# A change to a kernel

A Trainium2 kernel in raw Bass. Each change is traced through the code before it is run; then its result is given, and at the end why.

## The inputs

From the reference program:

~~~python
D_MODEL = 1024
BATCH = 1
SEQ = 1024
DEPTH = 1
DEC_BATCH = 8
DEC_SEQ = 16
PAST_LEN = 256
CHUNK = 64
N_HEADS_A = 16
HEAD_DIM = 64
D_ATT = N_HEADS_A * HEAD_DIM
D_RNN = D_MODEL
N_RNN_BLOCKS = 16
RNN_BLOCK = D_RNN // N_RNN_BLOCKS
CONV_WIDTH = 4
RGLRU_C = 8.0
N_GROUPS = 4
EXPERTS_PER_GROUP = 8
N_EXPERTS = N_GROUPS * EXPERTS_PER_GROUP
TOP_K = 2
D_EXPERT = 512
Q_BLOCK = 128
MOE_BLOCK = 128
FORGET_BIAS_INIT = 2.0
EPS = 1e-6
D_IN = 3 * D_ATT + N_HEADS_A + 2 * D_RNN
SPLITS = [D_ATT, 2 * D_ATT, 3 * D_ATT, 3 * D_ATT + N_HEADS_A, 3 * D_ATT + N_HEADS_A + D_RNN]
kernel_name = 'fox_rglru_hmoe_stream_step'
~~~

The reference program's inputs, by name, type and shape:

~~~text
x_prompt: float32 [1, 1024, 1024]
x_sample: float32 [8, 16, 1024]
cache_k: float32 [1, 8, 256, 16, 64]
cache_v: float32 [1, 8, 256, 16, 64]
cache_logf: float32 [1, 8, 256, 16]
state_conv: float32 [1, 8, 3, 1024]
state_h: float32 [1, 8, 1024]
c_prompt: float32 [1, 1024]
c_sample: float32 [8, 1024]
w_mod: float32 [1, 1024, 6144]
b_mod: float32 [1, 6144]
norm1: float32 [1, 1024]
w_in: float32 [1, 1024, 5136]
b_f: float32 [1, 16]
conv_w: float32 [1, 4, 1024]
conv_b: float32 [1, 1024]
w_r: float32 [1, 16, 64, 64]
b_r: float32 [1, 1024]
w_i: float32 [1, 16, 64, 64]
b_i: float32 [1, 1024]
rglru_lambda: float32 [1, 1024]
w_gate: float32 [1, 1024, 2048]
b_gate: float32 [1, 2048]
w_pa: float32 [1, 1024, 1024]
w_pb: float32 [1, 1024, 1024]
w_out: float32 [1, 1024, 1024]
norm2: float32 [1, 1024]
w_rg: float32 [1, 1024, 4]
b_rg: float32 [1, 4]
w_re: float32 [1, 1024, 32]
b_re: float32 [1, 32]
w1: float32 [1, 32, 1024, 512]
w3: float32 [1, 32, 1024, 512]
w2: float32 [1, 32, 512, 1024]
norm_f: float32 [1024]
~~~

## The kernel

This version passes the check below. Parts that the changes do not touch are left out, as marked.

~~~python
from contextlib import ExitStack
import concourse.bass as bass
from concourse import mybir
from concourse.alu_op_type import AluOpType as ALU
F32 = mybir.dt.float32
I32 = mybir.dt.int32
U32 = mybir.dt.uint32
F32R = mybir.dt.float32r
ACT = mybir.ActivationFunctionType
AX_X = mybir.AxisListType.X
P = 128
D = 1024
CH = D // P
SEQ = 1024
DB, DS = 8, 16
SMP = DB * DS
TOK = SEQ + SMP
NT = TOK // P
PT_ = SEQ // P
PAST = 256
LK = PAST + DS
H, HD = 16, 64
NC_ = DB + 1
G3 = 3
# ... lines 25 to 32 left out
BIG = 3.0e38
# ... lines 34 to 39 left out
        self.eng, self.sem, self.base, self.n = eng, sem, 0, 0
# ... lines 41 to 47 left out
def trunk(nc, a, o):
    (y_p, y_s, k_p, v_p, lf_p, cv_p, h_p, k_s, v_s, lf_s, cv_s, h_s) = o
    with ExitStack() as ctx:
        sems = {}
        def sem(name):
            if name not in sems:
                sems[name] = nc.alloc_semaphore(name=name)
            return sems[name]
# ... lines 56 to 62 left out
        def sb(name, shape, dt=F32):
# ... lines 64 to 70 left out
        WR = sb("weights", [P, 8192])
# ... lines 72 to 95 left out
        ident = sb("ident", [P, P])
# ... lines 97 to 100 left out
        cT = sb("cT", [P, CH, 32])
# ... lines 102 to 115 left out
        PS = ctx.enter_context(nc.psum_tensor("PS", [P, 8, 512], F32))
        def banks(b, n, parts=P):
            return PS[0:parts, b:b + n, :].rearrange("p b n -> p (b n)")
# ... lines 119 to 126 left out
        def spread(row, parts=P):
# ... lines 128 to 163 left out
        qb, kb = ([view(WR, 2048 + TOK * (2 * j + k), TOK) for j in range(2)] for k in range(2))
        sP = [[view(R4, 2 * D * k + (D - P * k) * hh, D - P * k) for hh in range(2)] for k in range(2)]
        Bt = [view(R4, 4 * D - 2 * P + 2 * D * j, 2, D) for j in range(2)]
        PTb = [[view(R4, 8 * D - 2 * P + 512 * hh, 512) for hh in range(2)], [view(R3, 8 * D + 512 * hh, 512) for hh in range(2)]]
        kst = view(mixtmp, 2 * P, NT, P)
        mod_v = [vtok[:, 4 * s:4 * s + 4, 0:512] for s in range(2)]
        mrow = [view(mixtmp, (2 + NT) * P + 1024 * (1 - k), 512) for k in range(2)]
        mn, ls, rl = small[:, 16:32], small[:, 32:48], small[:, 48:64]
# ... lines 172 to 225 left out
        def columns(whole, off, width=P):
# ... lines 227 to 230 left out
        def pieces(chunk, off, width):
            return view(R1, 0, CH, TOK)[:, chunk:chunk + D // width, off:off + width]
# ... lines 233 to 257 left out
        LAST = NT - 1
# ... lines 259 to 327 left out
        copy, tt, ts, stt = nc.vector.tensor_copy, nc.vector.tensor_tensor, nc.vector.tensor_scalar, nc.vector.scalar_tensor_tensor
        act, mm, tr = nc.scalar.activation, nc.tensor.matmul, nc.tensor.transpose
        def lo_of(eng, lo, x, hi):
            return eng.tensor_tensor(lo, x, hi.bitcast(F32), ALU.subtract)
        def product3(out, lh, ll, rh, rl, ready=None):
# ... lines 333 to 343 left out
        with nc.Block() as block:
            @block.sync
            def _(e):
# ... lines 347 to 414 left out
            def _(e):
# ... lines 416 to 424 left out
                for q in range(4):
                    rows_ = slice(32 * q, 32 * q + 32)
# ... lines 427 to 443 left out
            def _(e):
# ... lines 445 to 450 left out
                def rms_tile(t):
# ... lines 452 to 457 left out
                    act(rms[:, j:j + 1], ssq[:, j:j + 1], ACT.Sqrt, scale=1.0 / D, bias=eps).then_inc(sem("rms"), 1)
                def put_h(t):
                    e.wait_ge(sem("xn_T"), t + 1)
                    act(hTh[:, :, t * P:(t + 1) * P], banks(4 + 2 * (t % 2), 2).rearrange("p (c n) -> p c n", c=CH), ACT.Copy).then_inc(sem("h_hi"), 1)
# ... lines 462 to 474 left out
                act(B1[0], banks(4, 2), ACT.Copy).then_inc(sem("b1"), 1)
                e.wait_ge(sem("bc_s"), 1)
                act(B1[1], banks(0, 2), ACT.Copy).then_inc(sem("b1"), 1)
# ... lines 478 to 499 left out
                for n in range(G3):
                    e.wait_ge(sem("f_mm"), n + 1)
                    act(fz[:, n * NG:(n + 1) * NG], PS[0:H, 4 + n, 0:NG], ACT.Identity, bias=bf[:]).then_inc(sem("fz"), 1)
# ... lines 503 to 507 left out
                act(t8[:], t8[:], ACT.Exp, scale=-1.0).then_inc(sem("sp"), 1)
                e.wait_ge(sem("fa"), 1)
                act(fa, fa, ACT.Exp, scale=-1.0).then_inc(sem("fa"), 1)
                e.wait_ge(sem("sp"), 2)
                act(t8[:], t8[:], ACT.Ln, bias=ones[:, 0:1]).then_inc(sem("sp"), 1)
                e.wait_ge(sem("fa"), 2)
                act(fa, fa, ACT.Ln, bias=ones[0:H, 0:1]).then_inc(sem("fa"), 1)
                for q in range(NT + 1, 2 * NT, 2):
# ... lines 516 to 521 left out
                    if q == NT + 5:
                        e.wait_ge(sem("clf_ps"), 1)
                        act(Fs[:, :, 0:PAST], banks(4, 4, H).rearrange("p (b n) -> p b n", b=DB), ACT.Copy).then_inc(sem("Fs_old"), 1)
                for n in range(G3):
                    e.wait_ge(sem("q0_mm"), n + 1)
                    act(qb[0][:, n * NG:(n + 1) * NG], PS[:, 4 + n, 0:NG], ACT.Copy, scale=-(HD ** -0.5)).then_inc(sem("q0_ev"), 1)
            @block.vector
            def _(e):
# ... lines 530 to 533 left out
                copy(cT[:, :, 0:NC_], PS[:, 0, 0:CH * NC_].rearrange("p (c r) -> p c r", c=CH)).then_inc(sem("cT"), 1)
                nc.vector.memset(onesw, 1.0).then_inc(sem("onesw"), 1)
                def norm_tile(t):
# ... lines 537 to 541 left out
                    if t == 0 or t == PT_:
                        e.wait_ge(sem("b1"), k + 1)
                    e.wait_ge(sem("xn_scaled"), t + 1)
                    tt(xn[j], xn[j], B1[k], ALU.add).then_inc(sem("xn_made"), 1)
                def put_h(t):
                    cols = slice(t * P, (t + 1) * P)
                    e.wait_ge(sem("h_hi"), t + 1)
                    lo_of(nc.vector, hTl[:, :, cols], banks(4 + 2 * (t % 2), 2).rearrange("p (c n) -> p c n", c=CH), hTh[:, :, cols]).then_inc(sem("h_lo"), 1)
# ... lines 550 to 561 left out
                stt(out=A1[0], in0=banks(6, 2), scalar=1.0, in1=N1, op0=ALU.add, op1=ALU.mult).then_inc(sem("a1"), 1)
# ... lines 563 to 570 left out
                stt(out=A1[1], in0=banks(2, 2), scalar=1.0, in1=N1, op0=ALU.add, op1=ALU.mult).then_inc(sem("a1"), 1)
# ... lines 572 to 590 left out
                ts(lf, fz, 0.0, None, ALU.min).then_inc(sem("lf0"), 1)
# ... lines 592 to 601 left out
                ts(sp4, pT[:, :, R_LAM], -1.0, 0.0, ALU.mult, ALU.max).then_inc(sem("spd"), 1)
# ... lines 603 to 605 left out
                ts(sp8[:], sp4, -8.0, None, ALU.mult).then_inc(sem("spd"), 1)
                e.wait_ge(sem("spd"), 3)
                ts(sp4, sp4, 4.0, None, ALU.mult).then_inc(sem("sp4"), 1)
# ... lines 609 to 620 left out
                for n in range(G3):
                    e.wait_ge(sem("k0_mm"), n + 1)
                    copy(kb[0][:, n * NG:(n + 1) * NG], PS[:, n, 0:NG]).then_inc(sem("k0_ev"), 1)
            @block.tensor
            def _(e):
# ... lines 626 to 630 left out
                e.wait_ge(sem("cT"), 1)
# ... lines 632 to 638 left out
                for k, done in enumerate(("bc_p", "bc_s")):
                    for q in range(4):
                        rows_ = slice(32 * q, 32 * q + 32)
                        last = mm(PS[:, 4 * (1 - k) + q, :], sel[rows_, k, :], mrow0[rows_, :], start=True, stop=True)
                    last.then_inc(sem(done), 1)
                def turn_tile(t):
                    e.wait_ge(sem("xn_made"), t + 1)
                    if t < 2:
                        e.wait_ge(sem("a1" if t else "b1"), 1)
# ... lines 648 to 652 left out
                def v_product(q):
# ... lines 654 to 660 left out
                    else:
                        e.wait_ge(sem("b1" if q < 2 else "a1"), 2)
# ... lines 663 to 673 left out
                for c in range(CH):
                    last = tr(PS[:, 7, c * NR:(c + 1) * NR], prow[:, c * P:(c + 1) * P], ident[0:NR, 0:NR])
                last.then_inc(sem("pT_ps"), 1)
                e.wait_ge(sem("wf_lo"), 1)
                for n in range(G3):
                    cols = slice(n * NG, (n + 1) * NG)
                    product3(PS[:, 4 + n, 0:NG], lambda c: wfh[:, c, :], lambda c: wfl[:, c, :],
                             lambda c: hTh[:, c, cols], lambda c: hTl[:, c, cols]).then_inc(sem("f_mm"), 1)
                for q in range(NT, 2 * NT):
                    v_product(q)
                    if q == NT + 2:
                        e.wait_ge(sem("lf"), 1)
                        e.wait_ge(sem("pT"), 1)
                        for k in range(NT):
                            last = tr(PS[:, 7, CH * NR + k * H:CH * NR + (k + 1) * H], lf[:, k * P:(k + 1) * P], ident[0:H, 0:H])
                        last.then_inc(sem("lfT_ps"), 1)
                    if q == NT + 4:
# ... lines 691 to 693 left out
                        for b in range(DB):
                            for k in range(2):
                                last = tr(PS[0:H, 4 + b // 2, (b % 2) * PAST + k * P:(b % 2) * PAST + (k + 1) * P], clf[:, b, k, :], ident[:])
                        last.then_inc(sem("clf_ps"), 1)
                e.wait_ge(sem("Fs_old"), 1)
                for g in range(2 * G3):
                    keys, n = divmod(g, G3)
                    if n == 0:
                        e.wait_ge(sem("w0_lo"), keys + 1)
                    if g == G3:
                        e.wait_ge(sem("v_evA"), NT)
                        e.wait_ge(sem("v_evD"), NT)
                    wl, wh = (wkl, wkh) if keys else (wql, wqh)
                    cols = slice(n * NG, (n + 1) * NG)
                    product3(PS[:, n if keys else 4 + n, 0:NG], lambda c: wh[:, c, :], lambda c: wl[:, c, :],
                             lambda c: hTh[:, c, cols], lambda c: hTl[:, c, cols]).then_inc(sem("k0_mm" if keys else "q0_mm"), 1)
        clear_semaphores()
# ... lines 711 to 760 stand in the diff
            def _(e):
                def pair_weights(p, keys):
                    if p > 1:
                        e.wait_ge(sem("kg_mm" if keys else "qg_mm"), (p - 1) * G3)
                    e.dma_start(wk if keys else wq, w_in[:, :, p * P + (W_K if keys else W_Q):(p + 1) * P + (W_K if keys else W_Q)]).then_inc(sem("wk_in" if keys else "wq_in"), 16)
                def pair_sums(p):
                    if p >= 2:
                        for hh in range(2):
                            e.wait_ge(sem(f"ttr{hh}"), (p - 1) * PT_)
                    for hh in range(2):
                        e.dma_start(Bt[p % 2][:, hh, :], spread(F_d[2 * p + hh:2 * p + hh + 1, :])).then_inc(sem(f"Bt_in{p % 2}"), 16)
                def keys_out(p):
                    e.wait_ge(sem("ev0"), use[0]["k", p, 2] + 1)
                    e.wait_ge(sem("ev1"), use[1]["k", p, 1] + 1)
                    e.dma_start(k_p[0, 0].rearrange("(t p) h d -> p t (h d)", p=P)[:, :, p * P:(p + 1) * P], kst[:, 0:PT_, :]).then_inc(sem("k_out"), 16)
                    e.dma_start(k_s[0].rearrange("b t h d -> (b t) (h d)")[:, p * P:(p + 1) * P], kst[:, PT_, :]).then_inc(sem("k_out"), 16)
                def rows_out(p, k):
                    e.wait_ge(sem("ot_ev"), p * PT_ + 2 * k + 2)
# ... lines 779 to 795 left out
                def mod_weights(u):
                    if u >= 2:
                        e.wait_ge(sem("modv_mm"), u - 1)
                    group, c = 1 + u // CH, u % CH
                    e.dma_start(mod_v[u % 2], w_mod[:, c, 2 * D * group:2 * D * (group + 1)].rearrange("p (q n) -> p q n", q=4)).then_inc(sem(f"modv_w{u % 2}"), 16)
                for keys in (False, True):
                    pair_weights(1, keys)
                for p in range(CH):
# ... lines 804 to 824 left out
                    if p == CH - 1:
                        for hh in range(2):
                            e.wait_ge(sem(f"ttr{hh}"), GS)
# ... lines 828 to 835 left out
                    if p == CH - 2:
                        e.wait_ge(sem("kg_mm"), (CH - 1) * G3)
                        sample_keys(0)
                        for hh in range(2):
                            e.wait_ge(sem(f"ttr{hh}"), (CH - 1) * PT_)
# ... lines 841 to 855 left out
                def panels(m):
                    for k, (s, off) in enumerate((("xb_mm", W_X), ("gb_mm", W_G))):
                        if m is not None:
                            e.wait_ge(sem(s), m * 3)
                        e.dma_start(wx[k], w_in[:, :, bass.ds((0 if m is None else m) * P + off, P)]).then_inc(sem(f"wx_in{k}"), 16)
# ... lines 861 to 880 left out
                def panel_in(k):
# ... lines 882 to 891 left out
                    w, off = {"gate": (w_gate, D * q), "oa": (w_pa, 0), "ob": (w_pb, 0)}[kind]
                    e.dma_start(wm[mix_slot[k]], w[:, :, x % CH * P + off:(x % CH + 1) * P + off]).then_inc(sem(f"wm_in{mix_slot[k]}"), 16)
# ... lines 894 to 935 left out
            def _(e):
                def split_qk(p, keys):
                    e.wait_ge(sem("qk_hi"), p * 2 + keys - 1)
                    lo_of(e, wkl if keys else wql, wk if keys else wq, wkh if keys else wqh).then_inc(sem("qk_lo"), 1)
                def sample_part(p, keys):
                    if p:
                        e.wait_ge(sem("k_ev" if keys else "q_ev"), p * G3)
                    e.tensor_copy((kTs if keys else qTs)[:, p, :], (kb if keys else qb)[p % 2][:, SEQ:TOK]).then_inc(sem("qs_cp"), 1)
# ... lines 944 to 952 left out
                e.wait_ge(sem("ot_ev"), GS)
# ... lines 954 to 958 left out
                for b in range(DB):
# ... lines 960 to 964 left out
                    e.tensor_copy(qbd[j][0:HD, :, 0:DS], qTs[0:HD, :, cols]).then_inc(sem("qbd"), 1)
                    e.tensor_copy(qbd[j][HD:P, :, DS:2 * DS], qTs[HD:P, :, cols]).then_inc(sem("qbd"), 1)
# ... lines 967 to 1015 left out
                for n in range(G3):
                    with e.Fori(0, CH // 2 - (n == G3 - 1)) as i:
                        for j in range(2):
                            row_sum(n, i, j)
                row_sum(G3 - 1, CH // 2 - 1, 0)
            @block.scalar
            def _(e):
                count = e.alloc_register("count")
                def split_qk(p, keys):
                    e.wait_ge(sem("wk_in" if keys else "wq_in"), p * 16)
                    act(wkh if keys else wqh, wk if keys else wq, ACT.Copy).then_inc(sem("qk_hi"), 1)
                def put_q(p, n):
                    e.wait_ge(sem("qg_mm"), (p - 1) * G3 + n + 1)
# ... lines 1029 to 1050 stand in the diff
                    s = k // 2 % 2
                    e.wait_ge(sem("pv_mm"), g + 1)
                    if k % 2 == 0 and p * 2 + k // 4:
                        e.wait_ge(sem(f"oa_st{s}"), (p * 2 + k // 4) * 16)
                    act(ob[s][:, (1 - k % 2) * P:(2 - k % 2) * P], PS[:, 6, (g % 4) * P:(g % 4 + 1) * P], ACT.Copy).then_inc(sem("ot_ev"), 1)
                exps(0, 0)
                put_keys_out(0)
# ... lines 1058 to 1082 stand in the diff
                    act(kcT[b % 2][:, 0:4, 0:PAST], banks(0, 2).rearrange("p (c n) -> p c n", c=4), ACT.Copy).then_inc(sem("kc_A"), 1)
                def exps(b, g):
                    q = 2 * (b % 2) + g
                    e.wait_ge(sem("s_ttr"), 2 * b + g + 1)
                    act(sS[b % 2][:, g, :], sS[b % 2][:, g, :], ACT.Exp, scale=-1.0, bias=mn[:, q:q + 1], accum_out=ls[:, q:q + 1]).then_inc(sem("s_exp"), 1)
                def put_probs(b, g):
                    e.wait_ge(sem("s_tp"), 2 * b + g + 1)
                    act(PTs[b % 2][:, g, :, :], PS[:, 6, 0:3 * P].rearrange("p (k n) -> p k n", k=3), ACT.Copy).then_inc(sem("s_ptA"), 1)
# ... lines 1091 to 1093 left out
                def put_o(b):
                    e.wait_ge(sem("ot2_mm"), b + 1)
                    act(oas[0:HD, :, b * DS:(b + 1) * DS], PS[0:HD, 7, 256:512].rearrange("p (c n) -> p c n", c=CH)[:, :, 0:DS], ACT.Copy).then_inc(sem("so_A"), 1)
# ... lines 1097 to 1099 left out
                exps(0, 0)
                exps(0, 1)
                for t in range(DB):
# ... lines 1103 to 1109 left out
                    if t + 1 < DB:
                        exps(t + 1, 0)
                    put_probs(t, 1)
                    if t + 1 < DB:
                        exps(t + 1, 1)
# ... lines 1115 to 1121 left out
                def gates(i, j):
                    m = i * 2 + j
                    e.wait_ge(sem("scan"), m)
                    for n in range(G3):
# ... lines 1126 to 1130 left out
                        act(rr[:, cols], PS[:, b, 0:NG], ACT.Sigmoid, bias=pT[:, bass.ds(m, 1), R_BR]).then_inc(sem("sig"), 1)
                        act(ii[:, cols], PS[:, b + 1, 0:NG], ACT.Sigmoid, bias=pT[:, bass.ds(m, 1), R_BI]).then_inc(sem("sig"), 1)
# ... lines 1133 to 1135 left out
                    act(Rr, rr, ACT.Exp, scale=sp8[:, bass.ds(m, 1)]).then_inc(sem("decay"), 1)
# ... lines 1137 to 1139 left out
                    act(rr, rr, ACT.Tanh, scale=sp4[:, bass.ds(m, 1)]).then_inc(sem("tanh"), 1)
# ... lines 1141 to 1177 left out
                def put_gate(k):
                    _, x, q = mix_order[k]
# ... lines 1180 to 1182 left out
                    act(sg[x % 4][q], PS[:, panel_bank(k), 0:NG], ACT.Sigmoid, bias=pT[:, x % CH, R_BG + q:R_BG + q + 1]).then_inc(sem("sg"), 1)
                def last_gates(n):
# ... lines 1185 to 1190 left out
                    act(rr[:, cols], PS[:, b, 0:NG], ACT.Sigmoid, bias=pT[:, CH - 1, R_BR:R_BR + 1]).then_inc(sem("sig"), 1)
                    act(ii[:, cols], PS[:, b + 1, 0:NG], ACT.Sigmoid, bias=pT[:, CH - 1, R_BI:R_BI + 1]).then_inc(sem("sig"), 1)
# ... lines 1193 to 1210 left out
                act(Rr, rr, ACT.Exp, scale=sp8[:, CH - 1:CH]).then_inc(sem("decay"), 1)
                e.wait_ge(sem("decay"), CH)
                act(rr, rr, ACT.Tanh, scale=sp4[:, CH - 1:CH]).then_inc(sem("tanh"), 1)
# ... lines 1214 to 1225 left out
                act(hrow, banks(6, 2, 36), ACT.Copy).then_inc(sem("hrow"), 1)
# ... lines 1227 to 1253 left out
                        act(mth[j], mt[j], ACT.Copy).then_inc(sem("mt_first_hi"), 1)
                e.wait_ge(sem("hc_out"), 64)
            @block.vector
            def _(e):
                count, count2 = e.alloc_register("count"), e.alloc_register("count2")
                def put_k(p, n):
                    e.wait_ge(sem("kg_mm"), (p - 1) * G3 + n + 1)
# ... lines 1261 to 1268 stand in the diff
                    p, r = step_of(g)
                    if r == PT_ - 1:
                        if p >= 2:
                            e.wait_ge(sem(f"Bt_in{p % 2}"), p // 2 * 32)
                    else:
                        for hh in range(2):
                            e.wait_ge(sem(f"ttr{hh}"), g)
                    diag = Bt[p % 2][:, :, r * P:(r + 1) * P]
# ... lines 1277 to 1293 stand in the diff
                        e.wait_ge(sem("k_out"), p * 32)
                    if c:
# ... lines 1296 to 1304 stand in the diff
                    e.wait_ge(sem(f"modv_b{k}"), 16)
                    e.wait_ge(sem("modv_mm"), u1)
                    if n:
                        e.wait_ge(sem("modv_row"), n)
                    tt(mrow[k], PS[:, bank, :], mrow[k], ALU.add).then_inc(sem("modv_row"), 1)
                mask(0)
                scores(0, 0)
                scores(0, 1)
                put_keys_out(0, 0)
                mask(1)
# ... lines 1315 to 1343 stand in the diff
                def mask_new(b):
                    e.wait_ge(sem(f"sB_in{b % 2}"), b // 2 * 16 + 16)
                    tt(Bs[b % 2][:, :, PAST:LK], Bs[b % 2][:, :, PAST:LK], causal16[:].rearrange("p (a n) -> p a n", a=1).broadcast_to([P, 2, DS]), ALU.add).then_inc(sem("s_mask"), 1)
                def scores(b, g):
                    q = 2 * (b % 2) + g
                    e.wait_ge(sem("s_mask"), b + 1)
                    e.wait_ge(sem("sqk"), 2 * b + g + 1)
                    nc.vector.tensor_tensor_reduce(out=sS[b % 2][:, g, :], in0=PS[:, 4 + g, 0:LK], in1=Bs[b % 2][:, g, :], scale=1.0, scalar=BIG,
                                                   op0=ALU.add, op1=ALU.min, accum_out=mn[:, q:q + 1]).then_inc(sem("s_ttr"), 1)
                def put_o(b):
                    e.wait_ge(sem("ot2_mm"), b + 1)
                    copy(oas[HD:P, :, b * DS:(b + 1) * DS], PS[HD:P, 7, 256:512].rearrange("p (c n) -> p c n", c=CH)[:, :, DS:2 * DS]).then_inc(sem("so_D"), 1)
                def norm(b, g):
                    q = 2 * (b % 2) + g
                    e.wait_ge(sem("s_exp"), 2 * b + g + 1)
                    nc.vector.reciprocal(rl[:, q:q + 1], ls[:, q:q + 1]).then_inc(sem("s_rl"), 1)
                    e.wait_ge(sem("s_rl"), 2 * b + g + 1)
                    ts(sS[b % 2][:, g, :], sS[b % 2][:, g, :], rl[:, q:q + 1], None, ALU.mult).then_inc(sem("s_pn"), 1)
                put_keys(0)
                mask_new(0)
                scores(0, 0)
                scores(0, 1)
                put_keys(1)
                mask_new(1)
                norm(0, 0)
                norm(0, 1)
                for t in range(DB):
# ... lines 1371 to 1374 left out
                    if t + 1 < DB:
                        scores(t + 1, 0)
                        scores(t + 1, 1)
# ... lines 1378 to 1401 left out
                def recur(i, j):
# ... lines 1403 to 1412 left out
                    b0 = ii[:, SEQ:TOK].rearrange("p (b t) -> p b t", b=DB)[:, :, 0]
# ... lines 1414 to 1441 left out
                def gated(k):
                    _, x, q = mix_order[k]
# ... lines 1444 to 1458 left out
                def split_ob(n):
                    cols = slice(n * NG, (n + 1) * NG)
# ... lines 1461 to 1484 left out
                        e.wait_ge(sem("wo0_hi"), c // 2 + 1)
                        lo_of(nc.vector, wol[0][:, c:c + 2, :], wo[0][:, c:c + 2, :], woh[0][:, c:c + 2, :]).then_inc(sem("wo0_lo"), 1)
                    if k in mt_first:
                        e.wait_ge(sem("mt_first_hi"), mt_first[k] + 1)
                        lo_of(nc.vector, mtl[mt_first[k]], mt[mt_first[k]], mth[mt_first[k]]).then_inc(sem("mt_first_lo"), 1)
                e.wait_ge(sem("mixp"), XS)
                e.wait_ge(sem("mixd1"), XS // 2)
# ... lines 1492 to 1514 stand in the diff
                def turn_keys(p, c):
                    hh = c % 2
                    free_bank(hh, "k", p, c)
# ... lines 1518 to 1543 stand in the diff
                        p, keys, q = 1 + group // (2 * G3), group % (2 * G3) // G3, group % G3
                        if c == 0:
                            if q == 0:
                                e.wait_ge(sem("qk_lo"), p * 2 + keys - 1)
                            if q:
                                e.wait_ge(sem("k_ev" if keys else "q_ev"), (p - 1) * G3 + q)
                            elif keys:
                                e.wait_ge(sem("q_ev"), p * G3)
                            elif p > 1:
                                e.wait_ge(sem("k_ev"), (p - 1) * G3)
                        wl, wh = (wkl, wkh) if keys else (wql, wqh)
                        cols = slice(q * NG, (q + 1) * NG)
                        mm(PS[:, 7, 0:NG], wh[:, c, :], hTl[:, c, cols], start=c == 0, stop=False)
                        mm(PS[:, 7, 0:NG], wl[:, c, :], hTh[:, c, cols], start=False, stop=False)
                        last = mm(PS[:, 7, 0:NG], wh[:, c, :], hTh[:, c, cols], start=False, stop=c == CH - 1)
# ... lines 1559 to 1600 stand in the diff
                    if b:
                        e.wait_ge(sem("kc_A"), b)
                        e.wait_ge(sem("kc_D"), b)
                    for c in range(CH):
                        for k in range(2):
                            o_ = (c % 2) * PAST + k * P
                            last = tr(PS[:, c // 2, o_:o_ + P], kc[b % 2][:, k, c * P:(c + 1) * P], ident[:])
                        if c in (3, 7):
                            last.then_inc(sem("kc_ps"), 1)
                def sample_scores(b):
# ... lines 1611 to 1613 left out
                    for g in range(2):
                        if b:
                            e.wait_ge(sem("s_ttr"), 2 * b + g - 1)
                        for q in range(4):
                            last = mm(PS[32 * q:32 * q + 32, 4 + g, 0:LK], qbd[b % 2][:, 4 * g + q, :], kcT[b % 2][:, 4 * g + q, :], start=True, stop=True)
                        last.then_inc(sem("sqk"), 1)
                def turn_sample_probs(b, g):
# ... lines 1621 to 1623 left out
                    for k in range(2):
                        tr(PS[:, 6, k * P:(k + 1) * P], sS[b % 2][:, g, k * P:(k + 1) * P], ident[:])
                    tr(PS[0:DS, 6, 2 * P:3 * P], sS[b % 2][:, g, PAST:LK], ident[:]).then_inc(sem("s_tp"), 1)
                def sample_products(b):
# ... lines 1628 to 1631 left out
                    for g in range(2):
                        e.wait_ge(sem("s_ptA"), 2 * b + g + 1)
                        for k in range(2):
                            for q in range(4):
                                c, qs = 4 * g + q, slice(q * 32, q * 32 + 32)
                                mm(PS[qs, 7, g * P:(g + 1) * P], PTs[b % 2][:, g, k, qs], vc[b % 2][:, k, c * P:(c + 1) * P], start=k == 0, stop=False)
# ... lines 1638 to 1660 left out
                def gates(i, j, n):
# ... lines 1662 to 1670 left out
                    last.then_inc(sem(f"ri_done{j}") if n == G3 - 1 else sem("ri_mm"), 1)
# ... lines 1672 to 1707 left out
                def panel(k):
# ... lines 1709 to 1713 left out
                    elif kind == "gate":
                        e.wait_ge(sem("xb_ev1"), 4 * (CH // 2))
                        e.wait_ge(sem("gb_ev1"), G3 * (CH // 2))
# ... lines 1717 to 1744 left out
        with nc.Block() as block:
            @block.sync
            def _(e):
# ... lines 1748 to 1752 left out
                for t in range(2, NT):
                    j, n = t % 2, t // 2
                    e.wait_ge(sem(f"out_mm{j}"), n)
                    if t == 2 * NG // P:
                        e.wait_ge(sem("mix_st0"), G3 * CH // 2 * 16)
# ... lines 1758 to 1775 left out
                e.wait_ge(sem("h2_made1"), PT_ // 2)
                load_units(slice(0, 1), 0, (0, 1))
                e.wait_ge(sem("out_mm0"), PT_ // 2 + 1)
                for b in range(DB):
                    e.dma_start(G2[1][b * DS:(b + 1) * DS], spread(mod_d[b + 1:b + 2, bass.ds(5 * D, D)], DS)).then_inc(sem("g2_in"), 16)
                e.wait_ge(sem("h2_made0"), PT_ // 2 + 2)
                load_units(slice(0, 1), 0, (2, 3))
                e.dma_start(G2[0], spread(mod_d[0:1, bass.ds(5 * D, D)])).then_inc(sem("g2_in"), 16)
                e.wait_ge(sem("lg_mm1"), PT_ // 2)
                e.wait_ge(sem("lg_mm0"), PT_ // 2 + 1)
# ... lines 1786 to 1812 left out
            def _(e):
# ... lines 1814 to 1821 left out
                e.memset(g8, -BIG).then_inc(sem("iotas"), 1)
# ... lines 1823 to 1842 left out
                e.wait_ge(sem("h2_out0"), 16 * (PT_ // 2 + 1))
                e.wait_ge(sem("h2_out1"), 16 * (PT_ // 2))
# ... lines 1845 to 1873 left out
                    e.wait_ge(sem("both"), t + 1)
# ... lines 1875 to 1879 left out
            def _(e):
# ... lines 1881 to 1894 left out
                def last_square(h):
# ... lines 1896 to 1898 left out
                    act(junk[:, 512 * h:512 * (h + 1)], x1b[:, LAST, 512 * h:512 * (h + 1)], ACT.Square,
                        accum_out=ssq[:, 0:1] if h else ssq_a).then_inc(sem("ss2_b" if h else "ss2_a"), 1)
# ... lines 1901 to 2002 left out
                def first(t):
                    if t:
                        e.wait_ge(sem("both"), t)
# ... lines 2006 to 2026 left out
            def _(e):
# ... lines 2028 to 2034 left out
                def resid(t):
                    j, n = t % 2, t // 2
                    row = x1b[:, t, :]
# ... lines 2038 to 2042 left out
                def norm(t):
                    j, n = t % 2, t // 2
                    e.wait_ge(sem(f"rms2{j}"), n + 1)
                    nc.vector.reciprocal(rst[:, j:j + 1], rms[:, j:j + 1]).then_inc(sem("h2n"), 1)
                    e.wait_ge(sem(f"pre{j}"), n + 1)
                    e.wait_ge(sem("h2n"), t + 1)
                    stt(out=cut(h2[j], B2[0]), in0=cut(h2[j], B2[0]), scalar=rst[:, j:j + 1], in1=B2[0], op0=ALU.mult, op1=ALU.add).then_inc(sem(f"h2_made{j}"), 1)
                def last_resid(h):
                    row = half_of(x1b[:, LAST, :], h)
# ... lines 2052 to 2277 left out
                    stt(out=acc[j], in0=y01[1][t], scalar=wts[:, 1, t:t + 1], in1=first_ps, op0=ALU.mult, op1=ALU.add).then_inc(sem("both"), 1)
# ... lines 2279 to 2291 left out
            def _(e):
# ... lines 2293 to 2491 left out
~~~

## The check

Each version is built for the chip and then run in the instruction-level simulator with its race detector on. The run must end, and the outputs must be finite and agree with the reference within bounds. A version can fail by a data race, a semaphore race, a deadlock, NaN or inf, wrong values, a read of memory that it has not written, or a refusal by the build. The simulator fills memory that was never written with NaN and refuses most reads of bytes that still belong to an earlier tile. The race detector takes semaphore waits and drains, with what follows from them, as order. Queue order serves between TensorE's matmuls and transposes, except in the row-tile case below; on another engine it does not order a compute instruction's write after an earlier compute instruction's read, whatever the distance. It also counts as data races, when nothing orders them, two engines on one PSUM bank and 32-partition quadrant, reads included; two matmuls from different row tiles of one tiling mode into one bank and quadrant; and two Pool instructions in which different Q7 cores both read or both write the same 16 partitions, the cores being counted from each operand's start partition. A wait on an engine's compute instruction covers its earlier compute instructions. Most reads of SBUF or PSUM bytes last written under another tensor's name are refused, padding included.

## Change 1, to the kernel above

~~~diff
--- before.py
+++ after.py
@@ -711,50 +711,68 @@
         GS = CH * PT_
         def step_of(g):
             return g // PT_, PT_ - 1 - g % PT_
-        def chunks(r):
-            return range(1 + (r >= 4))
+        STEPS = ((0,), (1,), (2,), (3,), (4, 5), (6, 7))
+        NS, PER_PAIR = len(STEPS) * CH, len(STEPS)
+        def pair_of(w):
+            return divmod(w, PER_PAIR)
+        def tiles(w):
+            p, s = pair_of(w)
+            return [p * PT_ + k for k in STEPS[s]]
+        def width(g):
+            return (step_of(g)[1] + 1) * P
+        def parts(w):
+            t = tiles(w)
+            if len(t) == 1:
+                return (t[0], 0, 4), (t[0], 4, step_of(t[0])[1] + 1)
+            return tuple((g, 0, step_of(g)[1] + 1) for g in t)
+        def probs_of(g, hh):
+            return sP[at_step[g] % 2][hh][:, off_p[g]:off_p[g] + width(g)]
+        at_step = {g: w for w in range(NS) for g in tiles(w)}
+        off_p = {g: width(tiles(w)[0]) * n for w in range(NS) for n, g in enumerate(tiles(w))}
+        off_s = {g: (512 if step_of(g)[1] == 2 else off) for g, off in off_p.items()}
         use = ({}, {})
         def use_bank(hh, *what):
             use[hh][what] = len(use[hh])
         for p in range(CH + 1):
             if p:
-                for g in range(PT_ * (p - 1), PT_ * p):
-                    if g % PT_ == PT_ - 1 and p < CH:
+                for w in range(PER_PAIR * (p - 1), PER_PAIR * p):
+                    if w % PER_PAIR == PER_PAIR - 1 and p < CH:
                         use_bank(0, "k", p, 0)
                         use_bank(1, "k", p, 1)
-                    for c in chunks(step_of(g)[1]):
-                        use_bank(0, "p", g, c)
-                        use_bank(1, "p", g, c)
+                    for c in range(2):
+                        use_bank(0, "p", w, c)
+                        use_bank(1, "p", w, c)
             else:
                 use_bank(0, "k", 0, 0)
                 use_bank(1, "k", 0, 1)
             if p < CH:
                 use_bank(0, "k", p, 2)
-        def pieces(g):
-            p, r = step_of(g)
-            if p == CH - 1 or (p == CH - 2 and r == 0):
+        def pieces(w):
+            p, s = pair_of(w)
+            if p == CH - 1 or (p == CH - 2 and s == PER_PAIR - 1):
                 return 0, 0, 0
-            if p == 0 and r == PT_ - 1:
+            if w == 0:
                 return 0, 0, 8
-            if r >= 4:
-                return 3, 1, 4
-            return ((2, 0, 2), (4, 0, 0), (3, 0, 3) if p == 0 else (2, 0, 2), (3, 0, 3) if p == 0 else (2, 0, 2))[r]
+            if s == 4:
+                return (4, 4, 0) if p else (8, 0, 8)
+            return 3, 1, 4
         ends = {}
         n_done = 0
-        for g in range(GS):
-            for where, n in zip("amb", pieces(g)):
+        for w in range(NS):
+            for where, n in zip("amb", pieces(w)):
                 groups = range(n_done // CH, (n_done + n) // CH)
-                ends[g, where] = [(1 + k // (2 * G3), k % (2 * G3) // G3, k % G3) for k in groups]
+                ends[w, where] = [(1 + k // (2 * G3), k % (2 * G3) // G3, k % G3) for k in groups]
                 n_done += n
         assert n_done == (CH - 1) * 2 * G3 * CH
         MOD_SETS = ((0, 4, 1, 0), (4, 8, 1, 0), (8, 16, 7, 1))
         mod_at = {}
         for p in (CH - 3, CH - 2):
-            u = 4 * (p - CH + 3)
-            g = p * PT_ + 4
-            mod_at[g, "m"], mod_at[g + 1, "m"], mod_at[g + 1, "b"], mod_at[g + 2, "m"] = range(u, u + 4)
-        for r in range(PT_):
-            mod_at[(CH - 1) * PT_ + r, "m"] = CH + r
+            u, w = 4 * (p - CH + 3), p * PER_PAIR + 4
+            mod_at[w, "s"], mod_at[w, "b"] = (u, u + 1), (u + 2, u + 3)
+        last_mods = ((8,), (9, 10), (11, 12), (13,), (14, 15))
+        for r, us in enumerate(last_mods):
+            w = (CH - 1) * PER_PAIR + r
+            mod_at[w, "m"], mod_at[w, "b"] = us[:1], us[1:]
         mod_done = {u1 - 1: n for n, (_, u1, _, _) in enumerate(MOD_SETS)}
         with nc.Block() as block:
             @block.sync
@@ -1029,22 +1047,23 @@
                     if p >= 2:
                         e.wait_ge(sem("qs_cp"), 2 * (p - 1))
                     act(qb[p % 2][:, n * NG:(n + 1) * NG], PS[:, 7, 0:NG], ACT.Copy, scale=-(HD ** -0.5)).then_inc(sem("q_ev"), 1)
-                def put_queries(g, where):
-                    for p, keys, n in ends[g, where]:
+                def put_queries(w, where):
+                    for p, keys, n in ends[w, where]:
                         if not keys:
                             put_q(p, n)
                 def exps(g, hh):
-                    u, n = 2 * (g % PT_) + hh, (step_of(g)[1] + 1) * P
+                    u, row = 2 * (g % PT_) + hh, probs_of(g, hh)
                     e.wait_ge(sem(f"ttr{hh}"), g + 1)
-                    act(sP[g % 2][hh][:, 0:n], sP[g % 2][hh][:, 0:n], ACT.Exp, scale=-1.0, bias=mn[:, u:u + 1], accum_out=ls[:, u:u + 1]).then_inc(sem(f"exp{hh}"), 1)
+                    act(row, row, ACT.Exp, scale=-1.0, bias=mn[:, u:u + 1], accum_out=ls[:, u:u + 1]).then_inc(sem(f"exp{hh}"), 1)
                 def put_keys_out(p):
                     e.wait_ge(sem("tp1"), use[1]["k", p, 1] + 1)
                     if p:
                         e.wait_ge(sem("k_out"), p * 32)
                     act(kst[:, 4:8, :], PS[:, 5, :].rearrange("p (t n) -> p t n", t=4), ACT.Copy).then_inc(sem("ev1"), 1)
-                def put_turned(g, c):
-                    m = min(step_of(g)[1] + 1 - 4 * c, 4) * P
-                    e.wait_ge(sem("tp1"), use[1]["p", g, c] + 1)
+                def put_turned(w, c):
+                    _, b0, b1 = parts(w)[c]
+                    m = (b1 - b0) * P
+                    e.wait_ge(sem("tp1"), use[1]["p", w, c] + 1)
                     act(PTb[c][1][:, 0:m], PS[:, 5, 0:m], ACT.Copy).then_inc(sem("ev1"), 1)
                 def put_out(g):
                     p, k = divmod(g, PT_)
@@ -1058,25 +1077,30 @@
                 exps(0, 1)
                 for keys in (False, True):
                     split_qk(1, keys)
-                for g in range(GS):
-                    p, r = step_of(g)
-                    if g + 1 < GS:
-                        exps(g + 1, 0)
-                    if r == 2 and p + 2 < CH:
+                for w in range(NS):
+                    p, s = pair_of(w)
+                    ahead = tiles(w + 1) if w + 1 < NS else []
+                    for g in ahead[:1]:
+                        exps(g, 0)
+                    if s == 4 and p + 2 < CH:
                         split_qk(p + 2, False)
-                    put_queries(g, "a")
-                    if r == 0 and p + 1 < CH:
+                    put_queries(w, "a")
+                    if s == PER_PAIR - 1 and p + 1 < CH:
                         put_keys_out(p + 1)
-                    put_turned(g, 0)
-                    put_queries(g, "m")
-                    if g + 1 < GS:
-                        exps(g + 1, 1)
-                    if r >= 4:
-                        put_turned(g, 1)
-                    put_queries(g, "b")
-                    if r == 7 and 1 <= p < CH - 1:
+                    put_turned(w, 0)
+                    put_queries(w, "m")
+                    for g in ahead[:1]:
+                        exps(g, 1)
+                    for g in ahead[1:]:
+                        exps(g, 0)
+                    put_turned(w, 1)
+                    for g in ahead[1:]:
+                        exps(g, 1)
+                    put_queries(w, "b")
+                    if s == 0 and 1 <= p < CH - 1:
                         split_qk(p + 1, True)
-                    put_out(g)
+                    for g in tiles(w):
+                        put_out(g)
                 e.wait_ge(sem("qs_cp"), CH * 2)
                 def put_keys(b):
                     e.wait_ge(sem("kc_ps"), 2 * b + 1)
@@ -1261,8 +1285,8 @@
                     if p >= 2:
                         e.wait_ge(sem("qs_cp"), 2 * (p - 1))
                     copy(kb[p % 2][:, n * NG:(n + 1) * NG], PS[:, 7, 0:NG]).then_inc(sem("k_ev"), 1)
-                def put_keys_new(g, where):
-                    for p, keys, n in ends[g, where]:
+                def put_keys_new(w, where):
+                    for p, keys, n in ends[w, where]:
                         if keys:
                             put_k(p, n)
                 def mask(g):
@@ -1277,17 +1301,19 @@
                     tt(diag, diag, causal[:].rearrange("p (a n) -> p a n", a=1).broadcast_to([P, 2, P]), ALU.add).then_inc(sem("mask"), 1)
                 def scores(g, hh):
                     p, r = step_of(g)
-                    u, n = 2 * (g % PT_) + hh, (r + 1) * P
+                    u, n = 2 * (g % PT_) + hh, width(g)
                     e.wait_ge(sem("mask"), g + 1)
                     e.wait_ge(sem(f"s_mm{hh}"), g + 1)
-                    nc.vector.tensor_tensor_reduce(out=sP[g % 2][hh][:, 0:n], in0=banks(2 * hh, 2)[:, 0:n], in1=Bt[p % 2][:, hh, 0:n], scale=1.0, scalar=BIG,
+                    nc.vector.tensor_tensor_reduce(out=probs_of(g, hh), in0=banks(2 * hh, 2)[:, off_s[g]:off_s[g] + n], in1=Bt[p % 2][:, hh, 0:n], scale=1.0, scalar=BIG,
                                                    op0=ALU.add, op1=ALU.min, accum_out=mn[:, u:u + 1]).then_inc(sem(f"ttr{hh}"), 1)
+                recips = [0]
                 def norm(g, hh):
-                    u, n = 2 * (g % PT_) + hh, (step_of(g)[1] + 1) * P
+                    u, row = 2 * (g % PT_) + hh, probs_of(g, hh)
+                    recips[0] += 1
                     e.wait_ge(sem(f"exp{hh}"), g + 1)
                     nc.vector.reciprocal(rl[:, u:u + 1], ls[:, u:u + 1]).then_inc(sem("recip"), 1)
-                    e.wait_ge(sem("recip"), 2 * g + hh + 1)
-                    ts(sP[g % 2][hh][:, 0:n], sP[g % 2][hh][:, 0:n], rl[:, u:u + 1], None, ALU.mult).then_inc(sem(f"norm{hh}"), 1)
+                    e.wait_ge(sem("recip"), recips[0])
+                    ts(row, row, rl[:, u:u + 1], None, ALU.mult).then_inc(sem(f"norm{hh}"), 1)
                 def put_keys_out(p, c):
                     e.wait_ge(sem("tp0"), use[0]["k", p, c] + 1)
                     if p:
@@ -1296,9 +1322,10 @@
                         copy(kst[:, 8, :], PS[:, 4, 0:P]).then_inc(sem("ev0"), 1)
                     else:
                         copy(kst[:, 0:4, :], PS[:, 4, :].rearrange("p (t n) -> p t n", t=4)).then_inc(sem("ev0"), 1)
-                def put_turned(g, c):
-                    m = min(step_of(g)[1] + 1 - 4 * c, 4) * P
-                    e.wait_ge(sem("tp0"), use[0]["p", g, c] + 1)
+                def put_turned(w, c):
+                    _, b0, b1 = parts(w)[c]
+                    m = (b1 - b0) * P
+                    e.wait_ge(sem("tp0"), use[0]["p", w, c] + 1)
                     copy(PTb[c][0][:, 0:m], PS[:, 4, 0:m]).then_inc(sem("ev0"), 1)
                 def put_mod(n):
                     _, u1, bank, k = MOD_SETS[n]
@@ -1315,29 +1342,32 @@
                 put_keys_out(0, 2)
                 norm(0, 0)
                 norm(0, 1)
-                for g in range(GS):
-                    p, r = step_of(g)
-                    if g + 1 < GS:
-                        scores(g + 1, 0)
-                        scores(g + 1, 1)
-                    put_keys_new(g, "a")
-                    if r == 0 and p + 1 < CH:
+                for w in range(NS):
+                    p, s = pair_of(w)
+                    ahead = tiles(w + 1) if w + 1 < NS else []
+                    for n, g in enumerate(ahead):
+                        if n:
+                            mask(g)
+                        scores(g, 0)
+                        scores(g, 1)
+                    put_keys_new(w, "a")
+                    if s == PER_PAIR - 1 and p + 1 < CH:
                         put_keys_out(p + 1, 0)
-                    put_turned(g, 0)
-                    if g + 2 < GS:
-                        mask(g + 2)
-                    put_keys_new(g, "m")
-                    if g + 1 < GS:
-                        norm(g + 1, 0)
-                    if r >= 4:
-                        put_turned(g, 1)
-                    if r == 0 and p + 1 < CH:
+                    put_turned(w, 0)
+                    if w + 2 < NS:
+                        mask(tiles(w + 2)[0])
+                    put_keys_new(w, "m")
+                    for g in ahead:
+                        norm(g, 0)
+                    put_turned(w, 1)
+                    if s == PER_PAIR - 1 and p + 1 < CH:
                         put_keys_out(p + 1, 2)
-                    put_keys_new(g, "b")
-                    if g + 1 < GS:
-                        norm(g + 1, 1)
-                    if mod_at.get((g, "m")) in mod_done:
-                        put_mod(mod_done[mod_at[g, "m"]])
+                    put_keys_new(w, "b")
+                    for g in ahead:
+                        norm(g, 1)
+                    for u in mod_at.get((w, "b"), ()):
+                        if u in mod_done:
+                            put_mod(mod_done[u])
                 def put_keys(b):
                     e.wait_ge(sem("kc_ps"), 2 * b + 2)
                     copy(kcT[b % 2][:, 4:8, 0:PAST], banks(2, 2).rearrange("p (c n) -> p c n", c=4)).then_inc(sem("kc_D"), 1)
@@ -1492,23 +1522,25 @@
                 tt(tm[1][0], tm[1][0], tm[1][1], ALU.add).then_inc(sem("mix_last"), 1)
             @block.tensor
             def _(e):
-                def scores(g):
-                    p, r = step_of(g)
-                    j, n = p % 2, (r + 1) * P
-                    if r == PT_ - 1 and p:
+                def scores(w):
+                    p, s = pair_of(w)
+                    j, first = p % 2, tiles(w)[0]
+                    if s == 0 and p:
                         e.wait_ge(sem("q_ev"), p * G3)
                         e.wait_ge(sem("k_ev"), p * G3)
                         if p >= CH - 2:
                             e.wait_ge(sem("modv_row"), p - CH + 3)
-                    for c0 in range(0, n, 512):
-                        c1 = min(n, c0 + 512)
-                        for hh in range(2):
-                            rows_ = slice(hh * HD, (hh + 1) * HD)
-                            if g and c0 == 0:
-                                e.wait_ge(sem(f"ttr{hh}"), g)
-                            last = mm(PS[:, 2 * hh + c0 // 512, 0:c1 - c0], qb[j][rows_, r * P:(r + 1) * P], kb[j][rows_, c0:c1], start=True, stop=True)
-                            if c1 == n:
-                                last.then_inc(sem(f"s_mm{hh}"), 1)
+                    for g in tiles(w):
+                        r, n = step_of(g)[1], width(g)
+                        for c0 in range(0, n, 512):
+                            c1 = min(n, c0 + 512)
+                            for hh in range(2):
+                                rows_ = slice(hh * HD, (hh + 1) * HD)
+                                if g and g == first and c0 == 0:
+                                    e.wait_ge(sem(f"ttr{hh}"), g)
+                                last = mm(banks(2 * hh, 2)[:, off_s[g] + c0:off_s[g] + c1], qb[j][rows_, r * P:(r + 1) * P], kb[j][rows_, c0:c1], start=True, stop=True)
+                                if c1 == n:
+                                    last.then_inc(sem(f"s_mm{hh}"), 1)
                 def free_bank(hh, *what):
                     if use[hh][what]:
                         e.wait_ge(sem(f"ev{hh}"), use[hh][what])
@@ -1518,26 +1550,29 @@
                     for t in range(4 * c, min(4 * c + 4, NT)):
                         last = tr(PS[:, 4 + hh, (t % 4) * P:(t % 4 + 1) * P], kb[p % 2][:, t * P:(t + 1) * P], ident[:])
                     last.then_inc(sem(f"tp{hh}"), 1)
-                def turn_probs(g, c):
+                def turn_probs(w, c):
+                    g, b0, b1 = parts(w)[c]
                     for hh in range(2):
-                        free_bank(hh, "p", g, c)
-                        if c == 0:
+                        free_bank(hh, "p", w, c)
+                        if b0 == 0:
                             e.wait_ge(sem(f"norm{hh}"), g + 1)
-                        for b in range(4 * c, min(4 * c + 4, step_of(g)[1] + 1)):
-                            last = tr(PS[:, 4 + hh, (b % 4) * P:(b % 4 + 1) * P], sP[g % 2][hh][:, b * P:(b + 1) * P], ident[:])
+                        for b in range(b0, b1):
+                            last = tr(PS[:, 4 + hh, (b - b0) * P:(b - b0 + 1) * P], probs_of(g, hh)[:, b * P:(b + 1) * P], ident[:])
                         last.then_inc(sem(f"tp{hh}"), 1)
-                def values(g):
-                    p, r = step_of(g)
-                    if g >= 4:
-                        e.wait_ge(sem("ot_ev"), g - 3)
-                    for c in chunks(r):
+                def values(w):
+                    p = pair_of(w)[0]
+                    for c, (g, b0, b1) in enumerate(parts(w)):
+                        r = step_of(g)[1]
+                        if g >= 4 and b0 == 0:
+                            e.wait_ge(sem("ot_ev"), g - 3)
                         for hh in range(2):
-                            e.wait_ge(sem(f"ev{hh}"), use[hh]["p", g, c] + 1)
-                        for b in range(4 * c, min(4 * c + 4, r + 1)):
+                            e.wait_ge(sem(f"ev{hh}"), use[hh]["p", w, c] + 1)
+                        for b in range(b0, b1):
                             for hh in range(2):
                                 last = mm(PS[hh * HD:(hh + 1) * HD, 6, (g % 4) * P:(g % 4 + 1) * P], vtok[:, b, p * P + hh * HD:p * P + (hh + 1) * HD],
-                                          PTb[c][hh][:, (b % 4) * P:(b % 4 + 1) * P], start=b == 0, stop=b == r)
-                    last.then_inc(sem("pv_mm"), 1)
+                                          PTb[c][hh][:, (b - b0) * P:(b - b0 + 1) * P], start=b == 0, stop=b == r)
+                        if b1 == r + 1:
+                            last.then_inc(sem("pv_mm"), 1)
                 def project(first, n):
                     for k in range(first, first + n):
                         group, c = divmod(k, CH)
@@ -1559,42 +1594,40 @@
                         if c == CH - 1:
                             last.then_inc(sem("kg_mm" if keys else "qg_mm"), 1)
                     return first + n
-                def modulate(g, where):
-                    u = mod_at.get((g, where))
-                    if u is None:
-                        return
-                    u0, u1, bank, _ = next(x for x in MOD_SETS if u < x[1])
-                    if u == CH:
-                        e.wait_ge(sem("k_ev"), (CH - 1) * G3)
-                    elif u == u0:
-                        e.wait_ge(sem("ttr0"), g)
-                    e.wait_ge(sem(f"modv_w{u % 2}"), u // 2 * 16 + 16)
-                    for q in range(4):
-                        last = mm(PS[32 * q:32 * q + 32, bank, :], cT[:, u % CH, :], mod_v[u % 2][:, q, :], start=u == u0, stop=u == u1 - 1)
-                    last.then_inc(sem("modv_mm"), 1)
+                def modulate(w, where):
+                    for u in mod_at.get((w, where), ()):
+                        u0, u1, bank, _ = next(x for x in MOD_SETS if u < x[1])
+                        if u == CH:
+                            e.wait_ge(sem("k_ev"), (CH - 1) * G3)
+                        elif u == u0:
+                            e.wait_ge(sem("ttr0"), tiles(w + 1)[0])
+                        e.wait_ge(sem(f"modv_w{u % 2}"), u // 2 * 16 + 16)
+                        for q in range(4):
+                            last = mm(PS[32 * q:32 * q + 32, bank, :], cT[:, u % CH, :], mod_v[u % 2][:, q, :], start=u == u0, stop=u == u1 - 1)
+                        last.then_inc(sem("modv_mm"), 1)
                 done = 0
                 scores(0)
                 for c in range(G3):
                     turn_keys(0, c)
-                for g in range(GS):
-                    p, r = step_of(g)
-                    at_scores, at_turn, at_end = pieces(g)
-                    if g + 1 < GS:
-                        scores(g + 1)
+                for w in range(NS):
+                    p, s = pair_of(w)
+                    at_scores, at_turn, at_end = pieces(w)
+                    if w + 1 < NS:
+                        scores(w + 1)
+                    modulate(w, "s")
                     done = project(done, at_scores)
-                    if r == 0 and p + 1 < CH:
+                    if s == PER_PAIR - 1 and p + 1 < CH:
                         turn_keys(p + 1, 0)
                         turn_keys(p + 1, 1)
-                    turn_probs(g, 0)
+                    turn_probs(w, 0)
                     done = project(done, at_turn)
-                    modulate(g, "m")
-                    if r >= 4:
-                        turn_probs(g, 1)
-                    if r == 0 and p + 1 < CH:
+                    modulate(w, "m")
+                    turn_probs(w, 1)
+                    if s == PER_PAIR - 1 and p + 1 < CH:
                         turn_keys(p + 1, 2)
                     done = project(done, at_end)
-                    modulate(g, "b")
-                    values(g)
+                    modulate(w, "b")
+                    values(w)
                 e.wait_ge(sem("ot_ev"), GS)
                 def turn_cache(b):
                     e.wait_ge(sem(f"sk_in{b % 2}"), b // 2 * 16 + 16)
~~~

### Trace

1. The hunks, in order.
 - Setup: `STEPS` groups eight query tiles into six steps per pair. New names include `tiles`, `width`, `parts`, `probs_of`, `at_step`, `off_p`, `off_s`. `use`, `pieces`, `ends` and `mod_at` are now keyed by step.
 - Scalar helpers: `exps` on `probs_of` rows, `put_turned(w, c)` from PS bank 5.
 - Scalar loop: runs over `w`, with two exps chains and one `put_out` per tile.
 - Vector helpers: `scores` reads PS banks 0 to 3 at `off_s`; `norm` counts `recip` itself; `put_turned` copies bank 4.
 - Vector loop: masks and scores for one or two tiles ahead.
 - Tensor `scores(w)`: writes banks 0 to 3 at `off_s`, increments `s_mm{hh}`.
 - Tensor `turn_probs` (banks 4, 5) and `values` (bank 6, `pv_mm`).
 - Tensor `modulate` and main loop: a call may hold two units; banks 1 and 7.

2. Index values. `step_of(g)` gives r = 7 - g % 8. Steps s = 0..5 hold r = 7; 6; 5; 4; (3, 2); (1, 0). Widths are 1024; 896; 768; 640; (512, 384); (256, 128). `off_p` is 512 for r = 2 and 256 for r = 0. `off_s` is 512 for r = 2 and 256 for r = 0, so it equals `off_p`.

3. Do the rows fit `sP`? The halves are 1024 wide for k = 0 and 896 for k = 1. `PER_PAIR` = 6 is even, so parity follows s. Even steps need 1024, 768, 896; odd steps need 896, 640, 384. All fit, closed by `D - P * k`. Overwrite of the slot: `scores` on Vector for w + 1 waits `s_mm`, whose matmuls follow `turn_probs(w - 1)` in TensorE program order, so the transposes have read it.

4. Does `pieces` sum correctly? Pair 0: 8 + 3*8 + 16 + 8 = 56. Pairs 1 to 5: 48 each, 240. Pair 6: 40. The sum is 336 = 7 * 6 * 8, which satisfies the assert. At w = 5 the projection starts k = 48, group 6, and needs `qk_lo` >= 3; Scalar issues `split_qk(2, False)` at w = 4, before. It also needs `k_ev` >= 3, supplied by `put_keys_new(4, "b")`. No cycle here.

5. Bank use counts. In the last step of a pair TensorE turns keys 0 and 1, probs 0, probs 1, keys 2. Bank 4 order is k0, p0, p1, k2, and bank 5 is k1, p0, p1. The `use` loop assigns the same order, and Vector and Scalar evacuate in that order.

6. Masks. Is `mask(g)` in order and free of a cycle? At w = 3, ahead = (4, 5): scores(4), then `mask(5)` waits `ttr{hh}` >= 5, met by scores(4). Then `mask(6)` waits >= 6, met by scores(5). At w = 4: scores(6), mask(7), scores(7), mask(8). The counts stay g + 1. `recips` counts reciprocals in issue order, so its wait is for the one just issued.

7. Scores of step s = 4, w = 4. The r = 3 matmul fills bank 2hh, columns 0:512; r = 2 fills columns 512:896 of the two-bank view, which is bank 2hh + 1. Vector's read of g = 4 waits `s_mm{hh}` >= 5 and touches bank 2hh only, while TensorE may be writing bank 2hh + 1. No bank is shared.

8. Scores of step s = 5, w = 5, g = 6 and 7. TensorE issues, for g = 6, `mm(banks(0, 2)[:, 0:256])` and increments `s_mm0` to 7, then hh = 1 in bank 2. For g = 7 it writes `off_s` 256, so columns 256:384, which is bank 0 again (and bank 2 for hh = 1). The `ttr` wait is guarded by `g == first`, so g = 7 has none. Vector's `scores(6, 0)` waits `mask` >= 7 and `s_mm0` >= 7, then reads bank 0, columns 0:256, all partitions. Does anything order that read and the g = 7 write to bank 0?

9. Vector before `scores(6, 0)`: in iteration w = 4 it is the first instruction. The preceding ones are the norms of g = 4, 5, `put_turned(3, 1)` and so on, which wait on Scalar and on `tp0` of step 3. TensorE issues `scores(5)` after `values(3)`, so none of these covers the g = 7 matmul. In the other direction TensorE waits only `ttr{hh}` >= 6 at g = 6, before the read. Nothing orders the pair. The read and the write meet in one bank and all four quadrants. The Trainium skill's PSUM page says disjoint columns of one bank still collide between TensorE and VectorE, and the hardware does not arbitrate. This is an unordered pair on every schedule, first in pair 0 and again in each pair.

10. Could the same-row-tile rule matter too? g = 6 and g = 7 with the same hh use the same 64 rows and the same bank, so no row-tile clash. `start=True` of g = 7 clears bits only; g = 6 accumulates nothing further.

11. `values` at w = 4: g = 4 fills bank 6, columns 0:128, and increments `pv_mm` to 5. Then g = 5 writes bank 6, columns 128:256, after waits on `ev{hh}` for part 1 and `ot_ev` >= 2. Scalar's `put_turned(4, 1)` precedes its `put_out(4)`, which waits `pv_mm` >= 5 and reads bank 6. Is that read ordered with the g = 5 matmuls? `ev1` covers only what precedes `put_turned(4, 1)`, and `put_out(4)` comes later; `ot_ev` >= 2 is older. The answer is no: a second bank conflict, Scalar against TensorE. Across steps it is ordered, since `values(w + 1)` waits `ev1` after `put_out` of step w.

12. `PTb` reuse: `put_turned(w, 0)` waits the transposes of w, which follow `values(w - 1)` in TensorE order. Part widths are at most 512 columns. Closed.

13. `modulate`: at s = 4 of pair 5, u = 0 waits `ttr0` >= first tile of the next step, so bank 1's reader of r = 2 is done. Step s = 5 uses banks 0 and 2 only, which leaves bank 1 free. Unit 2 waits `modv_w0` for its second load, which the sync queue issues after `modv_mm` >= 1; unit 0 supplies it. No cycle shows in the printed lines.

14. Weighing. Counts, masks, capacities and waits show no deadlock and no illegal operand. Two unordered bank sharings stand: step 9 (bank 0 or 2, Vector read against the r = 0 scores matmul) and step 11 (bank 6, Scalar read against the second tile's value products). Both hold on every schedule as missing order. TensorE issues the g = 7 scores write before the bank 6 products of the same iteration. The forecast is a data race by PSUM bank conflict.

Verdict before the run: it fails with a data race (chance of passing: 4 in 100).

### Result

The version failed with a data race.

~~~text
PsumBankConflict: PSUM bank conflict (core 0): DVE READ(PS) and the earlier PE WRITE(PS) both use PSUM bank 0, partitions 0-31, and nothing orders them: the earlier instruction is PE instruction #1033 and engine DVE is only synchronized with PE instructions through #1031.
Prior Instruction I-6499 :  PE Matmult out=[dt.float32@PS_set+256:[[4096, 128], [1, 128]]] in=[dt.float32@weights_set+3200:[[8192, 64], [1, 128]], dt.float32@weights_set+2048:[[8192, 64], [1, 128]]] start_tensor_calc=True stop_tensor_calc=True tile_size=(64, 128) tile_position=(0, 0)  update:S[s_mm0]++1
Current Instruction I-4055 : DVE TENSOR_TENSOR_REDUCE_ADD_MIN wait:S[s_mm0]>=7 out=[dt.float32@region4_set+2048:[[9216, 128], [1, 256]], dt.float32@small_set+28:[[64, 128], [1, 1]]] in=[dt.float32@PS_set:[[4096, 128], [1, 256]], dt.float32@region4_set+3840:[[9216, 128], [1, 256]], 300000000000000000000000000000000000000, 1] isa_opcode=174 verify=True op_name=TENSOR_TENSOR_REDUCE_ADD_MIN rd1_en=True subdim=0 shape=CustomDveShape.TTSS imm2=0.0 row=1 perf_max=0 stateful=False 
~~~

## Trying a fix

Steps 8 and 9 found it: I-6499 is the g = 7 score product at bank 0 column 256, I-4055 is `scores(6, 0)`, and `s_mm0` >= 7 covers only PE #1031, not #1033. Waiting for both products spares `modulate`'s bank 1. Step 11's bank 6 slip is mended likewise.

~~~diff
--- before.py
+++ after.py
@@ -1069,5 +1069,5 @@
                     p, k = divmod(g, PT_)
                     s = k // 2 % 2
-                    e.wait_ge(sem("pv_mm"), g + 1)
+                    e.wait_ge(sem("pv_mm"), tiles(at_step[g])[-1] + 1)
                     if k % 2 == 0 and p * 2 + k // 4:
                         e.wait_ge(sem(f"oa_st{s}"), (p * 2 + k // 4) * 16)
@@ -1304,5 +1304,5 @@
                     u, n = 2 * (g % PT_) + hh, width(g)
                     e.wait_ge(sem("mask"), g + 1)
-                    e.wait_ge(sem(f"s_mm{hh}"), g + 1)
+                    e.wait_ge(sem(f"s_mm{hh}"), g + 1 + (r == 1))
                     nc.vector.tensor_tensor_reduce(out=probs_of(g, hh), in0=banks(2 * hh, 2)[:, off_s[g]:off_s[g] + n], in1=Bt[p % 2][:, hh, 0:n], scale=1.0, scalar=BIG,
                                                    op0=ALU.add, op1=ALU.min, accum_out=mn[:, u:u + 1]).then_inc(sem(f"ttr{hh}"), 1)
~~~

Both reads now follow the last write to their bank. TensorE issues the g = 7 scores without a wait on g = 6, and the second value product needs only `ev{hh}`, which precedes `put_out`, and older `ot_ev` counts, so neither wait closes a cycle. Bank 1 stays free for `modulate`. The remaining risk is the left-out sync order that loads `mod_v`, since four units now share one step. Chance of passing: 77 in 100.

The patched version passed the check.

The pass confirms both waits together: each reader now follows the last write to its bank. The `pv_mm` hunk was not tested alone, and the patched version was not run on a chip. The patch cures the fault. Besides the two forbidden overlaps it gives up permitted ones, such as that of the read of bank 0 by `scores(6, 0)` with the hh = 1 product of g = 6 in bank 2, which TensorE issues before the g = 7 product. The forecast's "`ev{hh}`, which precedes `put_out`" fits Scalar's `ev1`; `ev0` is counted by Vector, though it too needs no `put_out` of that step.

## Why change 1 failed

The rule that decides the case, stated in the check, goes by PSUM bank and 32-partition quadrant, so disjoint columns do not separate two engines. Before the change each tile's scores waited `ttr{hh}` >= g, so the earlier tile's read was over before the next tile's product was written.

On a chip. Accesses that overlap in time would do harm: the Trainium skill's PSUM page reports `PSUM_COLLISION`, status 1004 and wrong data read even at disjoint columns.

The trace in hindsight. The forecast was right. Steps 8 and 9 decided it and hold. The second conflict, in step 11, is real by the code though no run reported it: `put_out(4)` waited `pv_mm` >= 5 while g = 5 writes bank 6. The patched version waits `tiles(at_step[g])[-1] + 1`, here 6. Its pass also settles, in the simulator, the questions of cycles in steps 4, 6 and 13, and with them the try's doubt about the left-out order of the `mod_v` loads. Step 13 leans on left-out call sites of `mod_weights`, but it limits its finding to the printed lines.

To carry over. When a change packs two tiles' matmul outputs into one PSUM bank with a semaphore increment per tile, check that every access by another engine to that bank and quadrant is ordered with every matmul into it, even when the columns are disjoint: either the reader waits for the last matmul, as in the patch, or the later matmul waits for the read, as before the change.
